# A change to a kernel

A Trainium2 kernel in raw Bass. Each change is traced through the code before it is run; then its result is given, and at the end why.

## The inputs

From the reference program:

~~~python
D_MODEL = 1024
BATCH = 1
SEQ = 256
DEPTH = 2
GRID_W = 64
HEAD_DIM = 128
ATTN_WIDTH = D_MODEL
N_HEADS = ATTN_WIDTH // HEAD_DIM
N_KV_HEADS = 2
GROUP = N_HEADS // N_KV_HEADS
KV_WIDTH = N_KV_HEADS * HEAD_DIM
Q_BLOCK = 128
ROPE_THETA = 10000.0
ROPE_HALF = HEAD_DIM // 2
POOL_WINDOWS = (2, 4, 8, 16)
N_POOL_GROUPS = 4
POOL_WIDTH = D_MODEL // 2
POOL_GROUP_DIM = POOL_WIDTH // N_POOL_GROUPS
IN_COLS = ATTN_WIDTH + 2 * KV_WIDTH + POOL_WIDTH + 2 * D_MODEL
N_PEER_HEADS = 8
PEER_QUERY_DIM = 512
SUBKEY_DIM = PEER_QUERY_DIM // 2
N_KEYS = 128
N_EXPERTS = N_KEYS * N_KEYS
PEER_TOPK = 16
TOKEN_BLOCK = 128
N_ADA = 6
EPS = 1e-6
CTX_LEN = 256
N_HEADS_2 = 16
HEAD_DIM_2 = D_MODEL // N_HEADS_2
D_FF = 2816
N_MIXERS = 2
NA_KH_MAX = 8
NA_KW = 16
NA_QC = 16
NA_KBW = 2 * NA_KW
CONV_W = 3
ROPE_BASE = 10000.0
N_MOD = 9
N_NA_LAYERS = (DEPTH + N_MIXERS - 1) // N_MIXERS
N_CONV_LAYERS = DEPTH // N_MIXERS
DN_ALPHA = (2.0 * DEPTH) ** 0.25
LN_EPS = 1e-6
def setup_inputs(seed=0):
    out = dict(first_inputs(seed))
    for name, value in second_inputs(seed + 1).items():
        if name != "x":
            out[name + "_2"] = value
    return out
def setup_inputs(seed=0):
    import zlib
    import numpy as np
    out = dict(_drawn_inputs(seed))
    spreads = {}
    factors = {'ada_b': 3.935,
     'norm_mix_w': 3.745,
     'q_norm_w': 8.0,
     'k_norm_w': 8.0,
     'pool_scale': 4.09,
     'norm_ffn_w': 2.795,
     'ctx_2': 200.0,
     'ada_b_2': 4.44,
     'na_rpb_2': 64.0,
     'c_ctx_2': 8.0}
    for name, (base, spread) in spreads.items():
        noise = np.random.default_rng([zlib.crc32(name.encode()), seed]).standard_normal(out[name].shape)
        drawn = base * np.exp(spread * noise) if base else spread * noise
        out[name] = jnp.asarray(drawn.astype(out[name].dtype))
    for name, factor in factors.items():
        out[name] = (out[name] * factor).astype(out[name].dtype)
    return out
~~~

## The kernel

This version passes the check below. Parts that the changes do not touch are left out, as marked.

~~~python
from collections import namedtuple
import numpy as np
import concourse.bass as bass
from concourse import mybir
from concourse.alu_op_type import AluOpType as ALU
F32 = mybir.dt.float32
F32R = mybir.dt.float32r
U32 = mybir.dt.uint32
ACT = mybir.ActivationFunctionType
AX = mybir.AxisListType
P = 128
D = 1024
KT = D // P
T = 256
TT = T // P
DEPTH = 2
GRID_W = 64
EPS = 1e-6
HEADS, KV_HEADS, HEAD_DIM = 8, 2, 128
# ... lines 20 to 22 left out
ROW_UNITS = 12
# ... lines 24 to 26 left out
HEADS2, HEAD_DIM2 = 16, 64
# ... lines 28 to 50 left out
        at = (8, 9, 11, 12, 13, 15, 16, 18, 20, 23, 25, 28, 30) if l == 0 else \
# ... lines 52 to 74 left out
def plan():
# ... lines 76 to 103 left out
    add("na_o", KT, True)
# ... lines 105 to 131 left out
    for name, units, split, source, groups in rows:
        before = ROW_UNITS if name.startswith("w_in") else 0
        out[name] = Stage(name, units, split, source, place[name, 0], s, r, g - before)
# ... lines 135 to 147 left out
def operands_made():
# ... lines 149 to 152 left out
    order += [(name, KT) for name in ("ffn.0.0", "ffn.0.0.x", "kv_ctx", "qkv", "na_o", "ffn.0.1", "ffn.1.0", "conv_in",
# ... lines 154 to 159 left out
BOUNDARIES = ("na_o", "ffn.0.1", "ffn.1.0", "conv_o", "ffn.1.1")
NORM_OF = {"na_o": (0, 1), "ffn.0.1": (0, 2), "ffn.1.0": (1, 0), "conv_o": (1, 1), "ffn.1.1": (1, 2)}
def column_places():
    at, out = 0, {}
# ... lines 164 to 167 left out
TABLES = [("ident", P), ("iota", P), ("cos1", T), ("sin1", T), ("inv_count", POOL_GROUPS * T),
          ("cos2", T), ("sin2", T), ("cos2_q", T), ("sin2_q", T), ("swap2", P), ("mask", GRID_W)]
def table_places():
    at, out = 0, {}
# ... lines 172 to 183 left out
        self.at = {}
    def __call__(self, name, k=1):
        self.at[name] = self.at.get(name, 0) + k
        return self.at[name]
def build(nc, ctx, stream, columns, tables, x_in, ctx_in, rpb, c_rows, norm_rows, head_rows, h_spill, c_spill, gate_spill, out):
    stages, order, place, spans, folded_units, fold_at, _ = plan()
    fold_after = folds_after()
    made = operands_made()
# ... lines 192 to 195 left out
    def sem(name):
        return ctx.enter_context(nc.semaphore(name))
    X = sb("X", [P, KT, T])
    XHL = sb("XHL", [P, KT, 2, T], F32R)
    XH, XL = XHL[:, :, 0, :], XHL[:, :, 1, :]
# ... lines 201 to 215 left out
    c_rows_at = side[:, 0:2 * D]
    c_query = side[:, 0:D].rearrange("p (n w) -> p n w", w=D // 2)
# ... lines 218 to 223 left out
    ident = sb("ident", [P, P])
# ... lines 225 to 230 left out
        at = 72 * DEPTH if side else 72 * l
# ... lines 232 to 236 left out
    c_kept = sb("c_kept", [P, 2, D // 2])
    small = sb("small", [P, 64])
    UNREAD = 62
    XT = X[:, :, :].rearrange("p k t -> p (k t)").rearrange("p (n w) -> p n w", w=D)
# ... lines 241 to 244 left out
    def stat(at, n=1):
        return small[:, at:at + n]
    TOTAL, LOCAL, SPREAD, APART, BETWEEN, MEAN, VARIANCE, DEVIATION, INVERSE, OFFSET = (0, 4, 8, 12, 14, 16, 18, 20, 22, 24)
    banks = [ctx.enter_context(nc.psum_tensor(f"bank{i}", [P, 512], F32)) for i in range(8)]
    def A(at, n):
        return arena[:, at:at + n]
    def tiles(at, n, w=T):
# ... lines 252 to 255 left out
        at = col_at[name][0]
# ... lines 257 to 266 left out
    QUERY, SCORES, REPL, CAND, CREPL, EQ, PICK = 0, 8192, 12288, 14336, 16384, 18432, 20480
    VALS, IDXU, IDXF = 22528, 22784, 23040
    TOPV, TOPU, TOPA, TOPB, TMPU = 23296, 23424, 23552, 23680, 24192
    CHOICES = 24320
    CANDIDATES = 4 * TOPK + 4 * (TOPK - 4)
    DECODE, DECODED = 25088, 25088 + 5 * P
    CTX, BIAS, X2, TAB2, RMS2 = 0, 2048, 10240, 14336, 16128
# ... lines 274 to 279 stand in the diff
    GATED, SQUARED = 12288, 14336
    X2HL = in_arena("X2HL", [P, KT, 2, T], X2, F32R)
    first_pair = (XH, XL, XHL[:, :, :, :].rearrange("p k two t -> p k (two t)"))
    second_pair = (X2HL[:, :, 0, :], X2HL[:, :, 1, :], X2HL[:, :, :, :].rearrange("p k two t -> p k (two t)"))
    pool_pair = (in_arena("pool_h", [P, POOL_GROUPS, T], POOLX, F32R)[:, :, :],
                 in_arena("pool_l", [P, POOL_GROUPS, T], POOLX + POOL_GROUPS * T, F32R)[:, :, :])
    merged_pair = (in_arena("merged_h", [P, KT, T], MERGED, F32R)[:, :, :],
# ... lines 287 to 293 left out
    def heads_of(at, tt, keys=False):
        first = at + tt * TOKEN_HEADS
        return A(first + D, KV_HEADS * HEAD_DIM) if keys else A(first, D)
# ... lines 297 to 305 left out
    c_experts = tiles(SUMS + D, 2, D // 2)
    unread_experts, unread_ffn = tiles(SUMS, 2, D // 2), tiles(QT, 2, D // 2)
    token_sums = tiles(SUMS, TT, D)
# ... lines 309 to 314 left out
    def norm_row(n, which, half):
        at = NORM_ROWS[n] + D * which + HALF * half
# ... lines 317 to 343 left out
    xh_ready = sem("xh_ready")
    xl_ready = sem("xl_ready")
# ... lines 346 to 349 left out
    dve_step = sem("dve_step")
# ... lines 351 to 358 left out
    roped = sem("roped")
    gates_sig = sem("gates_sig")
    scores_ready = sem("scores_ready")
    negmax_ready = sem("negmax_ready")
    exp_done = sem("exp_done")
    probs_ready = sem("probs_ready")
# ... lines 365 to 370 stand in the diff
    sum_turned = sem("sum_turned")
    route_scores = sem("route_scores")
    route_evacuated = sem("route_evacuated")
    top_shifted = sem("top_shifted")
    top_exp = sem("top_exp")
    choices_ready = sem("choices_ready")
# ... lines 377 to 433 left out
    def ctx_tile_at(j, late):
        k, rest = divmod(j - late - CTX_FROM, 3)
# ... lines 436 to 441 left out
    def _(sp):
# ... lines 443 to 455 left out
        sp.dma_start(c_kept[:, :, :], c_rows[0, :, :].rearrange("p (n w) -> p n w", w=D // 2)).then_inc(c_loaded, 16)
# ... lines 457 to 516 left out
    def _(pool):
        pool.dma_start(X[:, :, :], x_in).then_inc(x_loaded, 16)
        pool.dma_start(cols[:, :], columns).then_inc(prepared, 16)
        pool.dma_start(ident[:, :], tables[:, tab_at["ident"][0]:tab_at["ident"][0] + P]).then_inc(prepared, 16)
        pool.dma_start(iota[:, :], tables[:, tab_at["iota"][0]:tab_at["iota"][0] + P]).then_inc(prepared, 16)
        pool.memset(mean_d[:, :], 1.0 / D).then_inc(constants_set, 1)
# ... lines 523 to 526 left out
        for n in range(2):
            pool.dma_start(c_rows_at[:, n * D:(n + 1) * D], c_rows[1 + n, :, :]).then_inc(rows_loaded, 16)
        for l in range(DEPTH):
# ... lines 530 to 534 left out
            if l == 0:
                pool.wait_ge(c_ready, 2)
                for n in range(2):
                    pool.dma_start(c_spill[n, :, :], c_rows_at[:, n * D:(n + 1) * D]).then_inc(c_stored, 16)
                pool.wait_ge(c_stored, 32)
            else:
                pool.wait_ge(scores_ready, HEADS * l + 1)
                pool.dma_start(c_query, c_spill[0, :, :].rearrange("p (n w) -> p n w", w=D // 2))\
                    .then_inc(query_c_loaded, 16)
                pool.dma_start(c_experts, c_spill[0, :, :].rearrange("p (n w) -> p n w", w=D // 2))\
                    .then_inc(experts_c_loaded, 16)
                pool.wait_ge(folded, folds_by("fold1.1", 47))
                pool.dma_start(c_kept[:, :, :], c_spill[1, :, :].rearrange("p (n w) -> p n w", w=D // 2))\
# ... lines 548 to 554 left out
        for k in range(KT):
            if k >= 2:
                pool.wait_ge(xl_ready, made["ffn.0.0"] - KT + k - 1)
            pool.dma_start(HS[:, k % 2, :], ctx_in[:, k, :]).then_inc(ctx_staged[k % 2], 16)
        pool.wait_ge(xl_ready, made["ffn.0.0"])
        pool.wait_ge(gate_done, KEYS * DEPTH)
        pool.dma_start(c_ffn, c_spill[0, :, :].rearrange("p (n w) -> p n w", w=D // 2)).then_inc(ffn_c_loaded, 16)
# ... lines 562 to 564 left out
        for qb in range(TT):
            for r2 in range(2):
                row = 2 * qb + r2
                dst = arena[64 * r2:64 * r2 + 64, BIAS + qb * HEADS2 * T:BIAS + (qb + 1) * HEADS2 * T]
                pool.dma_start(dst.rearrange("p (h r) -> p h r", h=HEADS2),
# ... lines 570 to 572 left out
        for n, name in enumerate(("ffn.0.0.x", "qkv")):
            pool.wait_ge(xl_ready, made[name])
# ... lines 575 to 581 left out
        def load_gate(n, name=None, units=(0, 0)):
# ... lines 583 to 585 left out
            for part, k in enumerate(units):
# ... lines 587 to 589 left out
                pool.dma_start(A(GATE_SPREAD, D)[:, at], gate_spill[n:n + 1, at].broadcast_to([P, HALF]))\
                    .then_inc(gate_loaded, 16)
        def load_norm(n, name, units):
            for part, k in enumerate(units):
                beside(name, k)
                which, quarter = divmod(part, 4)
                at = slice(T * quarter, T * (quarter + 1))
                pool.dma_start(A(NORM_ROWS[n] + D * which, D)[:, at],
# ... lines 598 to 610 left out
    def _(act):
# ... lines 612 to 614 left out
        def hi(st, k, i=0, per=0):
            s, q = st.s + k, place[st.name, k]
            for half in range(2):
# ... lines 618 to 621 left out
                act.activation(wh[:, n % 4, :], raw[:, q % 4, HALF * half:HALF * (half + 1)],
                               ACT.Copy).then_inc(hi_ready, 1)
# ... lines 624 to 655 left out
        def second_part(at):
            def evacuate(k, bank, released):
                act.activation(arena[:, bass.ds(at + k * T, T)], bank[:, T:2 * T], ACT.Copy).then_inc(parts_copied, 1)
            return evacuate
        def to_arena(at, func=ACT.Copy, scale=1.0):
# ... lines 661 to 664 left out
        def pairs(st, nin, func, hooks=None, then=None, opened=False):
# ... lines 666 to 674 left out
            def second_parts(j):
# ... lines 676 to 680 left out
                act.activation(AG[:, j % 2, :], banks[4 + (st.g + j) % 2][:, T:2 * T], ACT.Copy).then_inc(parts_copied, 1)
                group_done(st, j * per if j else 1)
                act.activation(AP_[:, j % 2, :], banks[6 + (st.g + j) % 2][:, T:2 * T], ACT.Copy).then_inc(parts_copied, 1)
# ... lines 684 to 720 left out
        def operand(ks, source, shift=None, pair=first_pair):
            for k in ks:
                act.wait_ge(m_ready, seen("m_ready"))
                if shift is None:
                    act.activation(pair[0][:, k, :], source[:, k, :], ACT.Copy).then_inc(xh_ready, 1)
                else:
                    act.activation(pair[0][:, k, :], source[:, k, :], ACT.Identity, bias=shift(k)).then_inc(xh_ready, 1)
# ... lines 728 to 735 left out
        def take_table(func):
            act.activation(small[:, UNREAD:UNREAD + 1], eps[:, 0:1], func)
        def token_root(bank, func, dst, updates=0):
# ... lines 739 to 742 left out
        def copy_sum(st):
            for half in range(2):
                sum_closed(act, st, half)
                act.activation(token_sums[:, 0, HALF * half:HALF * (half + 1)], banks[half][:, :],
                               ACT.Copy).then_inc(sum_copied[0], 1)
# ... lines 748 to 754 left out
        for l in range(DEPTH):
# ... lines 756 to 781 left out
            def normed_heads(tt, heads):
                for h in heads:
                    source = banks[6 + tt][:, (h - HEADS) * P:(h - HEADS + 1) * P] if h >= HEADS else \
                        banks[2 * tt + h // 4][:, (h % 4) * P:(h % 4 + 1) * P]
                    act.activation(A(PROJ + tt * TOKEN_HEADS + h * P, P), source, ACT.Copy,
# ... lines 787 to 799 left out
            for tt in range(TT):
                square_heads(tt, banks[6 + tt], D, KV_HEADS * HEAD_DIM)
            for tt in range(TT):
                act.activation(A(VN, 2 * T).rearrange("p (g n w) -> p g n w", g=KV_HEADS, w=P)[:, :, tt, :],
                               banks[6 + tt][:, T:2 * T].rearrange("p (g w) -> p g w", w=P),
                               ACT.Copy).then_inc(first_values, 1)
# ... lines 806 to 820 left out
            for c in range(5):
                act.wait_ge(head_turned, 5 * l + c + 1)
                act.activation(A(ROPED + 512 * c, 512), banks[TURN_BANKS[c]][:, :], ACT.Copy).then_inc(roped, 1)
# ... lines 824 to 830 left out
            def exps(h):
# ... lines 832 to 834 left out
                for qb in range(TT):
                    if hh >= 2:
                        act.wait_ge(transposed, hh - 1)
                    act.activation(A(PR + (h % 2) * 512 + qb * T, T), banks[HEAD_BANKS[h % 4]][:, qb * T:(qb + 1) * T],
                                   ACT.Exp, bias=small[:, o + 2 + qb:o + 3 + qb], scale=softmax_scale,
                                   accum_out=small[:, o + 4 + qb:o + 5 + qb]).then_inc(exp_done, 1)
# ... lines 841 to 846 left out
            for h in range(HEADS):
                hh = l * HEADS + h
                act.wait_ge(transposed, hh + 1)
                if hh >= 2:
                    act.wait_ge(pv_done, hh - 1)
                act.activation(A(PT + (h % 2) * 512, 512), banks[6 + h % 2][:, :], ACT.Copy).then_inc(pt_copied, 1)
                if h + 2 < HEADS:
                    exps(h + 2)
                act.wait_ge(pv_done, hh + 1)
                act.activation(XH[:, h, :], banks[2 + h % 2][:, 0:T], ACT.Copy).then_inc(xh_ready, 1)
# ... lines 857 to 871 left out
            for c in range(4):
                if c == 3:
                    hi(U, 0)
                for tt in range(TT):
# ... lines 876 to 879 left out
                    act.activation(A(SCORES + tt * LISTS * KEYS + c * 512, 512), banks[6 + tt][:, :],
                                   ACT.Copy).then_inc(route_evacuated, 1)
            def row_highs(j, i=0):
# ... lines 883 to 885 left out
                act.activation(AH[:, j % 2, :], AP_[:, j % 2, :], ACT.Copy).then_inc(row_high, 1)
            first = l * BATCHES
            for u in range(KEYS):
# ... lines 889 to 893 left out
                for b in batches_of(u):
                    act.wait_ge(unweighted_ready, first + b + 1)
                    act.wait_ge(onehots_free, first + b + 1)
                    for n in range(BATCH):
                        t = BATCH * b + n
                        last = act.activation(by_weight[:, b % 2, n * P:(n + 1) * P], unweighted[:, n * P:(n + 1) * P],
                                              ACT.Copy, scale=routed[:, 2, t:t + 1])
# ... lines 901 to 905 left out
                for b in batches_of(u - 2):
# ... lines 907 to 909 left out
                    act.activation(A(b * HOT, HOT), banks[b % 2][:, :], ACT.Copy).then_inc(gate_banks_free, 1)
# ... lines 911 to 921 left out
            for j in range(2 + unrolled // 4 * 4, KEYS):
# ... lines 923 to 925 left out
                if k is not None:
                    act.wait_ge(m_ready, seen("m_ready"))
                    act.activation(XH[:, k, :], HS[:, k % 2, :], ACT.Copy).then_inc(xh_ready, 1)
# ... lines 929 to 932 left out
        ctx_tiles, modul, rms = tiles(CTX, KT), tiles(TMP, KT), A(RMS2, T)
# ... lines 934 to 940 left out
        def order_gate(n):
            act.wait_ge(gate_loaded, 32 * (n + 1))
            act.activation(A(GATE_ROW, D).rearrange("p (k w) -> p k w", w=P),
                           A(GATE_SPREAD, D).rearrange("p (w k) -> p k w", k=KT), ACT.Copy).then_inc(gate_ready, 1)
        def token_statistics(n):
# ... lines 946 to 950 left out
            act.activation(stat(DEVIATION, TT), stat(VARIANCE, TT), ACT.Sqrt, bias=eps[:, 0:1],
                           scale=1.0 / D).then_inc(deviation_ready, 1)
        def boundary(n):
            token_statistics(n)
            act.wait_ge(inverse_ready, n + 1)
            part = XT[:, 0, T:D]
            act.activation(part, part, ACT.Identity, bias=stat(OFFSET), scale=stat(INVERSE)).then_inc(normed_first, 1)
            def round_tile(k):
# ... lines 959 to 962 left out
                act.activation(XH[:, k, :], modul[:, k, :], ACT.Copy).then_inc(xh_ready, 1)
# ... lines 964 to 984 left out
        def values(st, tokens):
            group_done(st, st.units - 1)
            for tt in range(TT):
                for half in range(2):
                    act.activation(A(VNAT + (tokens + tt) * D + HALF * half, HALF), banks[2 * tt + half][:, :],
                                   ACT.Copy).then_inc(v_ready, 1)
# ... lines 991 to 1008 left out
        product(st, None, 16, 24, then=stages["na_o"])
        values(st, 0)
        before = DEPTH * HEADS
        def exps2(n):
            act.wait_ge(negmax_ready, before + n + 1)
            if n >= 2:
                act.wait_ge(transposed, before + 2 * (n - 2) + 2)
            o = 8 * (n % 4)
            for i in range(2):
                act.activation(A(PR2 + (n % 2) * 1024 + i * 512, 512), banks[PAIR_BANKS[n % 2] + i][:, :], ACT.Exp,
# ... lines 1019 to 1025 stand in the diff
        for n in range(HEADS2):
            for i in range(2):
                act.wait_ge(transposed, before + 2 * n + i + 1)
                if n >= 2:
                    act.wait_ge(pv_done, before + n - 1)
                act.activation(A(PT2 + (n % 2) * 1024 + i * 512, 512), banks[2 + i][:, :],
# ... lines 1032 to 1040 stand in the diff
        product(stages["na_o"], then=stages["ffn.0.1"], both=True)
        boundary(0)
        pairs(stages["ffn.0.1"], 2, ACT.Silu, {18: lambda: order_gate(1)}, then=stages["ffn.1.0"], opened=True)
        take_table(ACT.Sqrt)
        hi(stages["ffn.1.0"], 1)
        boundary(1)
        pairs(stages["ffn.1.0"], 2, ACT.Silu, {18: lambda: order_gate(2)}, then=stages["conv_in"], opened=True)
# ... lines 1048 to 1064 left out
    def _(dve):
        seen = Seen()
        steps = Steps()
        tt_op = dve.tensor_tensor
        MUL, ADD, SUB = ALU.mult, ALU.add, ALU.subtract
# ... lines 1070 to 1073 left out
        def lo(st, k, i=0, per=0):
            s, q = st.s + k, place[st.name, k]
            for half in range(2):
                n = 2 * s + half
                dve.wait_ge(hi_ready, n + 1 + 2 * per * i)
                tt_op(wl[:, n % 4, :], raw[:, q % 4, HALF * half:HALF * (half + 1)], wh[:, n % 4, :].bitcast(F32),
                      SUB).then_inc(lo_ready, 1)
            if (st.name, k) in fold_after:
                fold(st.name, *fold_after[st.name, k])
        def fold(host, name, n):
            q = place[name, n]
            if name == "fold2":
                l, at = divmod(n, 72)
# ... lines 1087 to 1095 left out
            unit = raw[:, q % 4, :].rearrange("p (n w) -> p n w", w=D // 2)
# ... lines 1097 to 1141 left out
        def pairs(st, nin, combine, hooks=None, then=None, opened=False):
# ... lines 1143 to 1159 left out
            def middle(j, i, body):
# ... lines 1161 to 1177 left out
                tt_op(AL[:, j % 2, :], AP_[:, j % 2, :], AH[:, j % 2, :].bitcast(F32), SUB).then_inc(act_ready, 1)
# ... lines 1179 to 1209 left out
        def rest(ks, source, shift=None, pair=first_pair):
            for k in ks:
                dve.wait_ge(xh_ready, seen("xh_ready"))
                high = pair[0][:, k, :].bitcast(F32)
                if shift is None:
                    tt_op(pair[1][:, k, :], source[:, k, :], high, SUB).then_inc(xl_ready, 1)
                else:
                    dve.scalar_tensor_tensor(pair[1][:, k, :], source[:, k, :], shift(k), high, ADD,
                                             SUB).then_inc(xl_ready, 1)
# ... lines 1219 to 1251 left out
        def stream_sum(st, factor, view, semaphore):
            for half in range(2):
                sum_closed(dve, st, half)
                dve.tensor_copy(token_sums[:, 1, HALF * half:HALF * (half + 1)], banks[2 + half][:, :])\
                   .then_inc(sum_copied[1], 1)
            for k in range(KT):
                if k % 2 == 0:
                    dve.wait_ge(sum_turned, seen("sum_turned"))
                dve.scalar_tensor_tensor(view[:, k, :], turned_sum(k), factor(k), view[:, k, :], MUL,
                                         ADD).then_inc(semaphore, 1)
        def rest_of_head(k):
            dve.wait_ge(xh_ready, seen("xh_ready"))
            tt_op(XL[:, k, :], banks[6 + k % 2][:, 0:T], XH[:, k, :].bitcast(F32), SUB).then_inc(xl_ready, 1)
        def modulation(l, base, n, side):
            return second_mod(l, base + 8 * n, base + 8 * (n + 1), side)
        def operand_coefficients(l, base, side, weight, bias=None):
            step(dve.tensor_scalar(coef[:, 0, :], modulation(l, base, 1, side), 1.0, None, ADD))
            settle()
            if bias is not None:
                step(tt_op(coef[:, 1, :], column(bias, 0, KT), coef[:, 0, :], MUL))
                settle()
                step(tt_op(coef[:, 1, :], coef[:, 1, :], modulation(l, base, 0, side), ADD))
# ... lines 1274 to 1281 left out
        for l in range(DEPTH):
# ... lines 1283 to 1436 left out
            tt_op(pm, pm, u, SUB).then_inc(pool_ready, 1)
# ... lines 1438 to 1448 left out
            def maxes(h):
# ... lines 1450 to 1452 left out
                step(dve.reduce_max(small[:, o:o + 2], banks[HEAD_BANKS[h % 4]][:, :].rearrange("p (q k) -> p q k", q=TT), AX.X))
                settle()
                dve.tensor_scalar(small[:, o + 2:o + 4], small[:, o:o + 2], -softmax_scale, None, MUL)\
                   .then_inc(negmax_ready, 1)
            def normalise(h):
                hh = l * HEADS + h
                o = (h % 4) * 8
                dve.wait_ge(exp_done, 2 * (hh + 1))
                step(dve.reciprocal(small[:, o + 6:o + 8], small[:, o + 4:o + 6]))
                settle()
                for qb in range(TT):
                    p = A(PR + (h % 2) * 512 + qb * T, T)
                    dve.tensor_scalar(p, p, small[:, o + 6 + qb:o + 7 + qb], None, MUL).then_inc(probs_ready, 1)
# ... lines 1466 to 1486 left out
            for h in range(HEADS):
# ... lines 1488 to 1491 left out
                dve.wait_ge(xh_ready, seen("xh_ready"))
                tt_op(XL[:, h, :], banks[2 + h % 2][:, 0:T], XH[:, h, :].bitcast(F32), SUB).then_inc(xl_ready, 1)
# ... lines 1494 to 1517 left out
            for tt in range(TT):
# ... lines 1519 to 1578 left out
                tt_op(tiles(RW, PEER_HEADS, TOPK), topv, topv[:, :, 0:1].broadcast_to([P, PEER_HEADS, TOPK]),
                      SUB).then_inc(top_shifted, 1)
# ... lines 1581 to 1619 left out
            for tt in range(TT):
                dve.wait_ge(top_exp, seen("top_exp"))
                w3 = tiles(CHOICES + 384 * tt + 256, PEER_HEADS, TOPK)
                step(dve.reduce_sum(small[:, 0:PEER_HEADS], w3, AX.X))
                settle()
                step(dve.reciprocal(small[:, 8:8 + PEER_HEADS], small[:, 0:PEER_HEADS]))
                settle()
                tt_op(w3, w3, small[:, 8:16].unsqueeze(2).broadcast_to([P, PEER_HEADS, TOPK]),
# ... lines 1628 to 1658 left out
            def row_lows(j, i=0):
# ... lines 1660 to 1662 left out
                tt_op(AL[:, j % 2, :], AP_[:, j % 2, :], AH[:, j % 2, :].bitcast(F32), SUB).then_inc(row_ready, 1)
# ... lines 1664 to 1684 left out
            for j in range(2 + unrolled // 4 * 4, KEYS):
# ... lines 1686 to 1696 left out
                if k is not None:
                    dve.wait_ge(xh_ready, seen("xh_ready"))
                    tt_op(XL[:, k, :], HS[:, k % 2, :], XH[:, k, :].bitcast(F32), SUB).then_inc(xl_ready, 1)
# ... lines 1700 to 1703 left out
        ctx_tiles, modul, rms = tiles(CTX, KT), tiles(TMP, KT), A(RMS2, T)
# ... lines 1705 to 1720 left out
        def centre(view, tile_wise=True):
            dve.wait_ge(stat_ready, seen("stat_ready"))
            for k in range(KT):
                tt_op(view[:, k, :], view[:, k, :], banks[6][:, 0:T], SUB).then_inc(centred, 1)
# ... lines 1725 to 1771 left out
        def masked(n):
            dve.wait_ge(bias_loaded, 16 * TT * 2)
            part = A(BIAS, TT * HEADS2 * T).rearrange("p (n c) -> p n c", c=GRID_W)[:, n * eighth:(n + 1) * eighth, :]
            step(tt_op(part, part, spread(mask, eighth), ADD))
        eighth = TT * HEADS2 * ROWS // 8
# ... lines 1777 to 1799 left out
        def rope2(at, cos, sin, c, n):
            x = tiles(at + 512 * c, 2)
            step(tt_op(tiles(TMP, 2), x, spread(cos, 2), MUL))
# ... lines 1803 to 1807 left out
            tt_op(x, x, tiles(TMP, 2), ADD).then_inc(roped, 1)
# ... lines 1809 to 1813 left out
        for c, (a, b) in enumerate(((18, 20), (20, 21), (21, 23), (23, 24))):
            rope2(KTL, cos2, sin2, c, 4 + c)
            update_view((4 + c,))
            product(st, None, a, b, then=stages["na_o"])
        before = DEPTH * HEADS
        def maxes2(n):
            t, qb = divmod(n, 2)
            o = 8 * (n % 4)
            for i in range(2):
                bank = banks[PAIR_BANKS[n % 2] + i]
                dve.wait_ge(scores_ready, before + 2 * n + i + 1)
                step(tt_op(bank[:, 0:T], bank[:, 0:T], A(BIAS + (qb * HEADS2 + 2 * t + i) * T, T), ADD))
            for i in range(2):
                dve.wait_ge(dve_step, steps.n - 1)
# ... lines 1828 to 1852 stand in the diff
            operand_coefficients(next_l, next_base, 0, f"ln_g.{l}.{which}", f"ln_b.{l}.{which}")
        def lo_half(st, k, half):
            n, q = 2 * (st.s + k) + half, place[st.name, k]
            dve.wait_ge(hi_ready, n + 1)
            tt_op(wl[:, n % 4, :], raw[:, q % 4, HALF * half:HALF * (half + 1)], wh[:, n % 4, :].bitcast(F32),
                  SUB).then_inc(lo_ready, 1)
        def token_sums_closed(st, n):
# ... lines 1860 to 1897 left out
            step(tt_op(stat(APART, TT), stat(LOCAL, TT), stat(LOCAL + TT, TT), SUB))
# ... lines 1899 to 1913 left out
        def boundary(st, n, then):
# ... lines 1915 to 1919 left out
            for tt, a, b in ((0, 0, T), (1, 0, T), (1, T, D)):
# ... lines 1921 to 1957 left out
        def ffn(name, l, which, n, then, after=None):
# ... lines 1959 to 1971 left out
        product(stages["na_o"], None, then=stages["ffn.0.1"])
        boundary(stages["na_o"], 0, stages["ffn.0.1"])
# ... lines 1974 to 2048 left out
    def _(pe):
# ... lines 2050 to 2059 left out
        def tile(st, k, i, per, out, pair):
            awaited = st.name in made and k == 0 and per == 0
            for half in range(2):
                n = 2 * (st.s + k) + half
                pe.wait_ge(lo_ready, n + 1 + 2 * per * i)
                for kk in range(4):
                    kt = 4 * half + kk
                    if awaited:
                        pe.wait_ge(xl_ready, made[st.name] - KT + kt + 1)
                    last = three(out, n, P * kk, P * (kk + 1), pair[0][:, kt, :], pair[1][:, kt, :], kt == 0,
                                 kt == KT - 1)
                last.then_inc(halves_free, 1)
        def merged_passes(out, n, a, b, pair, kt):
            high, both = pair[0][:, kt, :], pair[2][:, kt, :]
            if kt < KT - 1:
                pe.matmul(out, wh[:, n % 4, a:b], both, start=kt == 0, stop=False, skip_group_check=True)
# ... lines 2076 to 2085 left out
        def merged_opening(st, outs, pair):
            for half in range(2):
                pe.wait_ge(lo_ready, 2 * (st.s + 1) + half + 1)
                for kk in range(4):
                    kt = 4 * half + kk
                    pe.wait_ge(xl_ready, made[st.name] - KT + kt + 1)
                    for c in range(2):
                        last = merged_passes(outs[c], 2 * (st.s + c) + half, P * kk, P * (kk + 1), pair, kt)
                        if kk == 3 and (half or c == 0):
                            last.then_inc(halves_free, 1 + (half and c))
        def opening(st, outs, pair, shared):
            for half in range(2):
                pe.wait_ge(lo_ready, 2 * (st.s + 1) + half + 1)
                for kk in range(4):
                    kt = 4 * half + kk
                    pe.wait_ge(xl_ready, made[st.name] - KT + kt + 1)
                    for c in range(2):
                        last = three(outs[c], 2 * (st.s + c) + half, P * kk, P * (kk + 1), pair[0][:, kt, :],
                                     pair[1][:, kt, :], kt == 0 and not (shared and c), kt == KT - 1 and not
# ... lines 2105 to 2107 left out
        def product(st, a=0, b=None, pair=first_pair, opened=False, merged=False):
            b = st.units if b is None else b
            def one(k, i, per):
# ... lines 2111 to 2114 left out
                elif merged:
                    pe.wait_ge(xl_ready, made[st.name])
# ... lines 2117 to 2160 left out
        def query_rows(st):
            for k in range(KT):
                pe.wait_ge(xl_ready, made[st.name] - KT + k + 1)
# ... lines 2164 to 2172 left out
        def key_rows(st):
            for k in range(KT):
                n = 2 * (st.s + KT) + k
                pe.wait_ge(lo_ready, n + 1)
                for tt in range(TT):
                    out, at = banks[6 + tt][:, :], slice(tt * P, (tt + 1) * P)
                    pe.matmul(out, XH[:, k, at], wh[:, n % 4, :], start=k == 0, stop=False)
                    pe.matmul(out, XH[:, k, at], wl[:, n % 4, :], start=False, stop=False)
                    last = pe.matmul(out, XL[:, k, at], wh[:, n % 4, :], start=False, stop=k == KT - 1)
                last.then_inc(halves_free, 1)
        def value_rows(st, a, b, pair):
            for k in range(a, b):
                kt = k - (st.units - KT)
                for half in range(2):
                    n = 2 * (st.s + k) + half
                    pe.wait_ge(lo_ready, n + 1)
                    for tt in range(TT):
                        out, at = banks[2 * tt + half][:, :], slice(tt * P, (tt + 1) * P)
                        high, low = pair[0][:, kt, at], pair[1][:, kt, at]
                        pe.matmul(out, high, wh[:, n % 4, :], start=kt == 0, stop=False)
                        pe.matmul(out, high, wl[:, n % 4, :], start=False, stop=False)
                        last = pe.matmul(out, low, wh[:, n % 4, :], start=False, stop=kt == KT - 1)
# ... lines 2195 to 2242 left out
        def turn_sum():
            for half in range(2):
# ... lines 2245 to 2247 left out
                for o in range(4 * half, 4 * half + 4):
                    for tt in range(TT):
                        last = pe.transpose(turned_sum(o)[:, tt * P:(tt + 1) * P], token_sums[:, tt, o * P:(o + 1) * P],
                                            ident[:, :])
# ... lines 2252 to 2265 left out
        for l in range(DEPTH):
# ... lines 2267 to 2274 left out
            for c in range(5):
                for h in (2 * c, 2 * c + 1):
                    for tt in range(TT):
                        last = pe.transpose(banks[TURN_BANKS[c]][:, (h % 2) * T + tt * P:(h % 2) * T + (tt + 1) * P],
                                            A(ROT + tt * TOKEN_HEADS + h * P, P), ident[:, :])
# ... lines 2280 to 2290 left out
            def scores(h):
                for qb in range(TT):
                    last = pe.matmul(banks[HEAD_BANKS[h % 4]][:, qb * T:(qb + 1) * T], A(ROPED + h * T + qb * P, P),
                                     A(ROPED + (8 + h // 4) * T, T), start=True, stop=True)
                last.then_inc(scores_ready, 1)
            def begin_projection(kt):
                st = stages[f"attn_o.{l}"]
                n = 2 * st.s + kt // 4
                if kt == 0:
                    pe.wait_ge(exp_done, 2 * HEADS * l + 2 * (HEADS - 3))
                    pe.wait_ge(lo_ready, 2 * st.s + 2)
                for k in (kt, kt + 1):
                    pe.wait_ge(xl_ready, made[st.name] - HEADS + k + 1)
                    last = three(banks[4 + st.g % 2][:, 0:T], n, P * (k % 4), P * (k % 4 + 1), first_pair[0][:, k, :],
                                 first_pair[1][:, k, :], k == 0, k == KT - 1)
                if kt % 4 == 2:
                    last.then_inc(halves_free, 1)
            def turn_probs(h):
                hh = l * HEADS + h
                pe.wait_ge(probs_ready, 2 * (hh + 1))
                if h >= 2:
                    pe.wait_ge(pt_copied, hh - 1)
                for qb in range(TT):
                    for kt in range(TT):
                        last = pe.transpose(banks[6 + h % 2][:, kt * T + qb * P:kt * T + (qb + 1) * P],
                                            A(PR + (h % 2) * 512 + qb * T + kt * P, P), ident[:, :])
# ... lines 2317 to 2323 left out
            for k in range(POOL_GROUPS):
                pe.wait_ge(xl_ready, made[st.name] - POOL_GROUPS + k + 1)
# ... lines 2326 to 2329 left out
            for h in range(HEADS):
                hh = l * HEADS + h
                if h + 3 < HEADS:
                    if h:
                        pe.wait_ge(exp_done, 2 * hh)
# ... lines 2335 to 2340 left out
                if h >= 2:
                    pe.wait_ge(xl_ready, made[f"attn_o.{l}"] - HEADS + h - 1)
                else:
                    pe.wait_ge(pool_gated, 4 * l + 3 + h)
                for kt in range(TT):
                    last = pe.matmul(banks[2 + h % 2][:, 0:T], A(VN + (h // 4) * T + kt * P, P),
                                     A(PT + (h % 2) * 512 + kt * T, T), start=kt == 0, stop=kt == TT - 1)
                last.then_inc(pv_done, 1)
# ... lines 2349 to 2382 left out
            for u in range(KEYS):
# ... lines 2384 to 2387 left out
                if u == TURN_AT:
                    for tt in range(TT):
                        pe.wait_ge(choices_ready, seen("choices_ready"))
                        for n in range(3):
                            last = pe.transpose(banks[tt][:, n * P:(n + 1) * P], A(CHOICES + 384 * tt + n * P, P),
                                                ident[:, :])
# ... lines 2394 to 2448 left out
        before = DEPTH * HEADS
        def scores2(n):
            t, qb = divmod(n, 2)
            at = t * T
            for keys, k_at in enumerate((KTL, KTC)):
                for i in range(2):
                    part = slice(64 * i, 64 * i + 64)
                    if n >= 2 and keys == 0:
                        pe.wait_ge(exp_done, 2 * before + 2 * (n - 2) + i + 1)
                    last = pe.matmul(banks[PAIR_BANKS[n % 2] + i][:, keys * T:(keys + 1) * T],
                                     arena[part, QT + at + qb * P:QT + at + (qb + 1) * P],
                                     arena[part, k_at + at:k_at + at + T], start=True, stop=True)
                    if keys:
# ... lines 2462 to 2468 stand in the diff
                    last = pe.transpose(banks[2 + i][:, kt * P:(kt + 1) * P],
                                        A(PR2 + (n % 2) * 1024 + i * 512 + kt * P, P), ident[:, :])
                last.then_inc(transposed, 1)
        def values2(n):
            t, qb = divmod(n, 2)
            if qb == 0 and t >= 2:
# ... lines 2475 to 2486 stand in the diff
        pe.wait_ge(roped, 5 * DEPTH + 8)
        pe.wait_ge(v_ready, 6)
        scores2(1)
        scores2(2)
        pe.wait_ge(v_ready, 8)
        turn_probs2(0)
        for n in range(HEADS2):
            if n + 3 < HEADS2:
                scores2(n + 3)
# ... lines 2496 to 2501 stand in the diff
                for half in range(2):
                    n = 2 * (st.s + k) + half
                    pe.wait_ge(lo_ready, n + 1)
                    for tt in range(TT):
                        out, at = banks[2 * tt + half][:, :], slice(tt * P, (tt + 1) * P)
                        high, low = XH[:, k, at], XL[:, k, at]
# ... lines 2508 to 2513 left out
        def boundary(n):
            pe.wait_ge(local_mean, len(CHUNKS) * n + 1)
            keep_busy(18, banks[4])
            for o in range(KT):
# ... lines 2518 to 2522 left out
                for tt in range(TT):
                    last = pe.transpose(turned_tile(n, o)[:, tt * P:(tt + 1) * P], XT[:, tt, o * P:(o + 1) * P],
                                        ident[:, :])
                if o % 2:
                    last.then_inc(pair_turned, 1)
        projection_rows(stages["na_o"], 0, KT - 1)
        pe.wait_ge(view_ready, 1 + 2 * KT)
        pe.wait_ge(xl_ready, made["na_o"])
        for tt in range(TT):
            for o in range(KT):
                last = pe.transpose(banks[4 + 2 * tt + o // 4][:, (o % 4) * P:(o % 4 + 1) * P],
                                    X[:, o, tt * P:(tt + 1) * P], ident[:, :])
        last.then_inc(base_turned, 1)
        projection_rows(stages["na_o"], KT - 1, KT)
# ... lines 2537 to 2550 left out
def shape_tables():
    at, n = table_places()
# ... lines 2553 to 2556 left out
    put("ident", np.eye(P, dtype=np.float32))
# ... lines 2558 to 2583 left out
    rope("2", HEAD_DIM2, 10000.0 ** (-np.arange(16) / 16))
    for name in ("cos2", "sin2"):
        a, w = at[name]
        put(name + "_q", out[:, a:a + w] * HEAD_DIM2 ** -0.5)
# ... lines 2588 to 2597 left out
def column_units(w):
    return w.reshape(D, -1, P).transpose(1, 2, 0)
def fill_stream(i):
# ... lines 2601 to 2603 left out
        at = stages[name].source
        stream[at:at + len(units)] = units
    for l in range(DEPTH):
        w, k_end = i["w_in"][l], HEADS * HEAD_DIM + 2 * KV_HEADS * HEAD_DIM
        put(f"w_in.{l}", np.concatenate([
            w[:, :D].reshape(KT, P, UNIT),
            w[:, D:k_end].reshape(KT // 2, 2, P, HALF).transpose(0, 2, 1, 3).reshape(KT // 2, P, UNIT),
# ... lines 2611 to 2634 left out
    at = stages["qkv"].source + 2 * KT
    stream[at:at + KT] = i["na_w_qkv_2"][0][:, 2 * D:].reshape(KT, P, UNIT)
    put("na_o", i["na_w_out_2"][0].reshape(KT, P, UNIT))
# ... lines 2638 to 2641 left out
    at, n = column_places()
# ... lines 2643 to 2663 left out
def skewed_bias(rpb):
    pad = GRID_W - NA_KW
    padded = np.zeros((HEADS2, RPB_H, RPB_W + 2 * pad), np.float32)
    padded[:, :, pad:pad + RPB_W] = rpb
    rows = [padded[:, :, GRID_W - 1 - qc:2 * GRID_W - 1 - qc] for qc in range(GRID_W)]
    return np.stack(rows).reshape(GRID_W, HEADS2, RPB_H * GRID_W)
def kernel(**inputs):
# ... lines 2671 to 2674 left out
    arrays = {
        "stream": fill_stream(i), "columns": fill_columns(i), "tables": shape_tables(),
        "x_t": transposed_tokens(i["x"]), "ctx_t": transposed_tokens(i["ctx_2"]), "rpb": skewed_bias(i["na_rpb_2"][0]),
        "c_rows": np.stack([np.tile(i[name].reshape(1, D), (P, 1)) for name in ("c", "c_2", "c_ctx_2")]),
# ... lines 2679 to 2684 left out
    out = nc.dram_tensor("out_t", (P, TT, D), F32, kind="ExternalOutput").ap()
    h_spill = nc.dram_tensor("h_spill", (KEYS, P, T), F32, kind="Internal").ap()
    c_spill = nc.dram_tensor("c_spill", (2, P, D), F32, kind="Internal").ap()
    gate_spill = nc.dram_tensor("gate_spill", (len(BOUNDARIES), D), F32, kind="Internal").ap()
# ... lines 2689 to 2692 left out
    return np.ascontiguousarray(y.transpose(1, 0, 2).reshape(T, D))[None]
~~~

## The check

Each version is built for the chip and then run in the instruction-level simulator with its race detector on. The run must end, and the outputs must be finite and agree with the reference within bounds. A version can fail by a data race, a semaphore race, a deadlock, NaN or inf, wrong values, a read of memory that it has not written, or a refusal by the build. The simulator fills memory that was never written with NaN and refuses most reads of bytes that still belong to an earlier tile.

## Change 1, to the kernel above

~~~diff
--- before.py
+++ after.py
@@ -274,6 +274,7 @@
     QT, KTL, KTC, TMP, VNAT = 16384, 18432, 22528, 26624, 28672
     ZSQ = VNAT
     PR2, PT2 = 10240, 12288
+    HEAD_TOKENS = TMP
     CONV, CU, CT = 16384, 2048, 4352
     GATE_ROW, GATE_SPREAD = 0, 1024
     NORM_ROWS = (22528, 24576, 28672, 30720, 6400)
@@ -365,6 +366,8 @@
     transposed = sem("transposed")
     pt_copied = sem("pt_copied")
     pv_done = sem("pv_done")
+    second_scaled = sem("second_scaled")
+    second_turned = sem("second_turned")
     pool_ready = sem("pool_ready")
     pool_gated = sem("pool_gated")
     sum_copied = [sem(f"sum_copied{i}") for i in range(TT)]
@@ -1019,7 +1022,7 @@
                                bias=small[:, o + 2 + i:o + 3 + i], scale=1.0,
                                accum_out=small[:, o + 4 + i:o + 5 + i]).then_inc(exp_done, 1)
         def head_pair_out(t):
-            act.wait_ge(pv_done, before + 2 * t + 2)
+            act.wait_ge(second_turned, 2 * t + 2)
             act.activation(XH[:, t, :], banks[6 + t % 2][:, 0:T], ACT.Copy).then_inc(xh_ready, 1)
         exps2(0)
         exps2(1)
@@ -1032,9 +1035,9 @@
                                ACT.Copy).then_inc(pt_copied, 1)
             if n + 2 < HEADS2:
                 exps2(n + 2)
-            if n % 2 == 0 and n:
+            if n % 2 and n > 1:
                 head_pair_out(n // 2 - 1)
-            if n == 9:
+            if n == 10:
                 order_gate(0)
         head_pair_out(KT - 1)
         take_table(ACT.Sqrt)
@@ -1828,25 +1831,36 @@
                 step(dve.reduce_max(small[:, o + i:o + i + 1], banks[PAIR_BANKS[n % 2] + i][:, :], AX.X))
             settle()
             dve.tensor_scalar(small[:, o + 2:o + 4], small[:, o:o + 2], -1.0, None, MUL).then_inc(negmax_ready, 1)
-        def normalise2(n):
+        def inverse2(n):
             o = 8 * (n % 4)
             dve.wait_ge(exp_done, 2 * before + 2 * n + 2)
             step(dve.reciprocal(small[:, o + 6:o + 8], small[:, o + 4:o + 6]))
+        def scaled2(n):
+            t, qb = divmod(n, 2)
+            o = 8 * (n % 4)
+            dve.wait_ge(pv_done, before + n + 1)
             settle()
+            if n >= 2:
+                dve.wait_ge(second_turned, n - 1)
             for i in range(2):
-                p = A(PR2 + (n % 2) * 1024 + i * 512, 512)
-                dve.tensor_scalar(p, p, small[:, o + 6 + i:o + 7 + i], None, MUL).then_inc(probs_ready, 1)
+                at = T + qb * P + i * HEAD_DIM2
+                dve.tensor_scalar(A(HEAD_TOKENS + (n % 2) * P + i * HEAD_DIM2, HEAD_DIM2),
+                                  banks[6 + t % 2][:, at:at + HEAD_DIM2], small[:, o + 6 + i:o + 7 + i], None,
+                                  MUL).then_inc(second_scaled, 1)
         maxes2(0)
         maxes2(1)
-        normalise2(0)
+        inverse2(0)
         maxes2(2)
         for n in range(HEADS2):
             if n + 1 < HEADS2:
-                normalise2(n + 1)
+                inverse2(n + 1)
             if n + 3 < HEADS2:
                 maxes2(n + 3)
-            if n % 2 == 0 and n:
+            if n:
+                scaled2(n - 1)
+            if n % 2 and n > 1:
                 rest_of_head(n // 2 - 1)
+        scaled2(HEADS2 - 1)
         rest_of_head(KT - 1)
         add_bias(0, 2, 48, 72)
         def coefficients(l, which, next_l, next_base):
@@ -2462,7 +2476,7 @@
                         last.then_inc(scores_ready, 1)
         def turn_probs2(n):
             for i in range(2):
-                pe.wait_ge(probs_ready, 2 * before + 2 * n + i + 1)
+                pe.wait_ge(exp_done, 2 * before + 2 * n + i + 1)
                 if n:
                     pe.wait_ge(pt_copied, 2 * 8 + 2 * (n - 1) + i + 1)
                 for kt in range(4):
@@ -2475,12 +2489,18 @@
                 pe.wait_ge(xl_ready, made["na_o"] - KT + t - 1)
             for i in range(2):
                 pe.wait_ge(pt_copied, 2 * 8 + 2 * n + i + 1)
-            for kt in range(4):
-                for i in range(2):
-                    last = pe.matmul(banks[6 + t % 2][64 * i:64 * i + 64, qb * P:(qb + 1) * P],
-                                     A(VNAT + kt * D + (2 * t + i) * HEAD_DIM2, HEAD_DIM2),
-                                     A(PT2 + (n % 2) * 1024 + i * 512 + kt * P, P), start=kt == 0, stop=kt == 3)
+            for i in range(2):
+                at = T + qb * P + i * HEAD_DIM2
+                for kt in range(4):
+                    last = pe.matmul(banks[6 + t % 2][:, at:at + HEAD_DIM2],
+                                     A(PT2 + (n % 2) * 1024 + i * 512 + kt * P, P),
+                                     A(VNAT + kt * D + (2 * t + i) * HEAD_DIM2, HEAD_DIM2), start=kt == 0, stop=kt == 3)
             last.then_inc(pv_done, 1)
+        def turn_head(n):
+            t, qb = divmod(n, 2)
+            pe.wait_ge(second_scaled, 2 * n + 2)
+            pe.transpose(banks[6 + t % 2][:, qb * P:(qb + 1) * P], A(HEAD_TOKENS + (n % 2) * P, P),
+                         ident[:, :]).then_inc(second_turned, 1)
         pe.wait_ge(roped, 5 * DEPTH + 5)
         scores2(0)
         value_rows(stages["qkv"], 23, 24, second_pair)
@@ -2496,6 +2516,9 @@
             if n + 1 < HEADS2:
                 turn_probs2(n + 1)
             values2(n)
+            if n:
+                turn_head(n - 1)
+        turn_head(HEADS2 - 1)
         def projection_rows(st, a, b):
             for k in range(a, b):
                 pe.wait_ge(xl_ready, made[st.name] - KT + k + 1)
~~~

### Trace

1. The hunks, in order.
- `HEAD_TOKENS = TMP`: arena columns 26624 to 26879.
- New semaphores `second_scaled`, `second_turned`.
- ACT `head_pair_out` waits on `second_turned` instead of `pv_done`.
- ACT loop: `head_pair_out` moves to odd n > 1, `order_gate(0)` to n == 10.
- DVE: `normalise2` splits into `inverse2` (reciprocal into `small`) and `scaled2` (reads `banks[6 + t % 2]` from column T, writes `HEAD_TOKENS`). The `probs_ready` increments go. `rest_of_head` moves to odd n.
- PE `turn_probs2` waits on `exp_done`.
- PE `values2` swaps operands and writes columns T upward. `turn_head` is new and writes columns 0 to 255.
- PE loop calls `turn_head(n - 1)` after `values2(n)`, then `turn_head(15)`.

2. Indices. `before` = 16, `KT` = 8, `divmod(n, 2)` gives (t, qb). Both n = 2t and n = 2t+1 use bank 6 + t % 2. For `values2`, `at` = 256 + 128qb + 64i: 256, 320 for even n, 384, 448 for odd n, ending at 512. The stationary operand is the 128×128 block of `PT2` (keys by queries), the moving one 64 columns of `VNAT`, so the output is 128 queries by 64 columns. The reciprocal is per query partition, which matches. `turn_head` turns 128 tokens by 128 features into columns `qb * P`, the layout `XH[:, t, :]` expects. All operands are fp32, and `tensor_scalar` takes one PSUM input with an SBUF pointer scalar, both legal.

3. Accumulation. The loop is i outer, kt inner, so group i = 0 closes before `start` of i = 1 clears the bank's bits. Clearing leaves data, and finished columns are only read afterwards. Each of the four ranges keeps its sum.

4. Is `scaled2(n)` kept apart from PE writes to the same bank? The Trainium skill, page "PSUM — Partial Sum Buffer", says two engines on one bank and quadrant collide even at disjoint columns, so guards must be per bank. Take n = 0:
- `scaled2(0)` waits `pv_done` ≥ 17, raised by the last matmul of `values2(0)`, then reads bank 6, columns 256 to 383, all partitions.
- PE trip 1 runs `scores2(4)`, `turn_probs2(2)`, `values2(1)`, which writes bank 6, columns 384 to 511.
- `values2(1)` waits only `pt_copied` ≥ 19, 20. The `xl_ready` wait needs `qb == 0 and t >= 2`. The wait on `second_scaled` ≥ 2 sits in `turn_head(0)`, after `values2(1)`.

5. Does a chain through other semaphores order them? DVE order: `maxes2(0)`, `maxes2(1)`, `inverse2(0)`, `maxes2(2)`; trip 0: `inverse2(1)`, `maxes2(3)`; trip 1: `inverse2(2)`, `maxes2(4)`, `scaled2(0)`.
- Before `values2(1)` PE has waited for `exp_done` ≥ 38 (`turn_probs2(2)`; `scores2(4)` asks the same). That is `exps2(2)`, which needs `negmax_ready` from `maxes2(2)`, earlier than `scaled2(0)`. So PE knows nothing of `scaled2(0)` finishing.
- In reverse, DVE before `scaled2(0)` has `pv_done` ≥ 17, `scores_ready` of `scores2(4)`, and `exp_done` ≥ 38. `scores2(4)` is issued before `values2(1)`. ACT issues `exps2(2)` in trip 0 after waits on `transposed` only. So DVE does not know `values2(1)` has finished.

The DVE read and the PE write on bank 6 are unordered. Timing makes overlap likely: `maxes2(4)` follows `scores2(4)` while PE runs eight transposes and then the eight matmuls of `values2(1)`.

6. Middle and last trips. `scaled2(6)` reads bank 7 (t = 3); `values2(7)` writes bank 7, knowing `exps2(8)` and so `maxes2(8)` from DVE trip 5, while `scaled2(6)` stands in trip 7. `scaled2(14)` and `values2(15)` repeat it on bank 7. Eight such pairs exist.

7. The other accesses to banks 6 and 7.
- `turn_head(0)` after `second_scaled` ≥ 2 writes bank 6 while `scaled2(1)` may read it? `scaled2(1)` waits `pv_done` ≥ 18, and `if n >= 2` skips the `second_turned` wait. `turn_head(0)` is issued right after `values2(1)`. For `scaled2(3)` the wait is `second_turned` ≥ 2, which is `turn_head(1)`, not `turn_head(2)`. In between stands `maxes2(n + 4)`: before `scaled2(1)` in trip 2 comes `maxes2(5)`, waiting on `scores2(5)`, issued after `turn_head(0)`. The Trainium skill, page "TensorE: Matmul & The Clock Gate", states matmuls complete in program order and a transpose is a matmul, so this closes while `n + 3 < HEADS2`. For `scaled2(13)` (trip 14) the last is `maxes2(15)`, whose scores come in PE trip 12, before `turn_head(12)`; `scaled2(13)` waits `second_turned` ≥ 12 only, so `turn_head(12)` on bank 6 is open. `scaled2(15)` against `turn_head(14)` on bank 7 is open likewise.
- `head_pair_out(0)` waits `second_turned` ≥ 2, after `turn_head(1)`, which followed both scalings of bank 6. `rest_of_head(0)` follows through `xh_ready`. `values2(4)` waits `xl_ready` for tile 0 before rewriting bank 6. That chain holds.

8. `HEAD_TOKENS`. Slot n % 2 is written by `scaled2(n)` and read by `turn_head(n)` after `second_scaled` ≥ 2n+2. The rewrite by `scaled2(n + 2)` waits `second_turned` ≥ n+1, which is `turn_head(n)`. The earlier `TMP` users in `rope2` end before `roped` ≥ 18, which PE awaits before `scores2(1)`; lines 1803 to 1807 are left out.

9. `small`. Slot `o = 8 * (n % 4)`: `inverse2(n)` writes o+6, `scaled2(n)` reads it after `settle()`, two trips later, and `inverse2(n + 4)` comes after that. `exps2(n + 4)` rewrites o+4 after `maxes2(n + 4)`, which follows `inverse2(n)` and a `settle()`. With `normalise2` gone, `PR2` is written by ACT alone, read under `exp_done`, and reused under the `transposed` wait.

10. Deadlock and counts. `turn_head(0)` needs `scaled2(0)`, which needs `scores2(4)`, `exps2(2)`, `values2(0)`, all earlier on PE or reachable. `values2(4)` needs `rest_of_head(0)` in DVE trip 3, needing `head_pair_out(0)` in ACT trip 3 (`turn_head(1)`, PE trip 2), `scores2(6)` and `exps2(4)` (ACT trip 2). ACT trip 3 needs `transposed` of `turn_probs2(3)`, PE trip 2. No cycle appears. Odd n from 3 to 15 gives t = 0 to 6, plus the final 7: eight tiles, `second_turned` ends at 16. Each new semaphore has one incrementing engine.

11. Weighing. Layout, counts and SBUF reuse hold. The first fault met is step 5: `scaled2(0)` reading bank 6 while `values2(1)` writes it, unordered on every schedule, then the later pairs and the tail cases of step 7. The columns are disjoint, so the forecast rests on the bank rule; whether the detector tracks by bank the Trainium skill does not say, though the check names a PSUM bank conflict as a race. The forecast is a failure by data race.

Verdict before the run: it fails with a data race (chance of passing: 12 in 100).

### Result

The version failed with a data race.

~~~text
PsumBankConflict: PSUM bank conflict (core 0): DVE READ(bank6) and the earlier PE WRITE(bank6) both use PSUM bank 6, partitions 0-31, and nothing orders them: the earlier instruction is PE instruction #16930 and engine DVE is only synchronized with PE instructions through #16914.
Prior Instruction I-34160 :  PE Matmult out=[dt.float32@bank6_set+448:[[512, 128], [1, 64]]] in=[dt.float32@arena_set+31808:[[32768, 128], [1, 64]], dt.float32@arena_set+14208:[[32768, 128], [1, 128]]] start_tensor_calc=False stop_tensor_calc=True tile_size=(128, 128) tile_position=(0, 0)  update:S[pv_done]++1
Current Instruction I-17752 : DVE TensorScalarPtr wait:S[dve_step]>=873 out=[dt.float32@arena_set+26624:[[32768, 128], [1, 64]]] in=[dt.float32@bank6_set+256:[[512, 128], [1, 64]], dt.float32@small_set+6:[[64, 128], [1, 1]]] op0=AluOpType.mult reverse0=False op1=AluOpType.bypass reverse1=False apply_transpose=False is_tensor_scalar_addr=False is_scalar_tensor_tensor=False is_tensor_tensor_scan=False negate_second_output=False  update:S[second_scaled]++1
~~~

## Trying a fix

Step 5 found it: PE #16930 is the last matmul of `values2(1)` (bank6+448), and `scaled2(0)` reads bank6+256 knowing PE only through #16914. PE must await `second_scaled` before `values2(n)`. Calling `turn_head(n - 1)` first supplies that wait and closes step 7's tail pairs.

~~~diff
--- before.py
+++ after.py
@@ -2516,7 +2516,7 @@
             if n + 1 < HEADS2:
                 turn_probs2(n + 1)
-            values2(n)
             if n:
                 turn_head(n - 1)
+            values2(n)
         turn_head(HEADS2 - 1)
         def projection_rows(st, a, b):
~~~

`values2(n)` now follows the `second_scaled` wait of `turn_head(n - 1)`, and `pv_done` of `values2(n)` covers that transpose before `scaled2(n)` reads. The new risk is a deadlock: `scaled2(n - 1)` needs `scores2(n + 3)`, `exps2(n + 1)` and `values2(n - 1)`, all ahead of it, so no cycle appears. Counts and buffers stay the same. A hidden fault at left-out lines, such as the earlier use of `TMP`, remains possible. Chance of passing: 86 in 100.

The patched version passed the check.

The run confirms the moved call: no bank conflict, race or deadlock shows in the simulator, though the patched version was not run on a chip. It is a cure. At odd n the wait separates users of one bank. At even n from 2 to 14, `values2(n)` uses the other bank, so its wait for `scaled2(n - 1)` is more order than that conflict needs. The try's "must" is too strong: for the reported pair, `scaled2(0)` could instead wait until `values2(1)` has raised `pv_done` (not run). The forecast's doubt about `TMP` rested on left-out lines.

## Why change 1 failed

The rule is in the Trainium skill, "PSUM — Partial Sum Buffer": two engines must not use one bank and quadrant at the same time, even at disjoint columns. In the original kernel the bank's first reader, `head_pair_out`, waited for `before + 2 * t + 2`, after both `values2` calls. By that page a chip raises `PSUM_COLLISION` and can return wrong data to the reader when the accesses overlap in time (not run).

The trace in hindsight. The forecast of a data race was right. Steps 4 and 5 decided it; their counts (17, 19, 20, 38) recompute.

One phrase in step 5 is false: `exps2(2)` is issued "after waits on `transposed` only". It also waits for `negmax_ready` 19, which comes from DVE itself and leaves the finding intact.

The message settles step 11's doubt: the detector tracks by bank. Step 11's words that the check names a PSUM bank conflict as a race are false: the check as printed names a data race and a semaphore race and says nothing of PSUM banks. Step 5's "overlap likely" is a timing guess, not run.

The later pairs of step 6 and the tail cases of step 7 follow from the code, but no run shows them alone. The patched version orders them all by the same moved call. Step 8 rested on left-out lines of `rope2`; the passing run shows no conflict there.

To carry over. When a change adds or moves an access to a PSUM bank, list every access of another engine to the same bank and 32-partition quadrant, reads and writes alike and whatever the columns. Check that in each such pair one access waits for the other to complete, directly or through a chain of waits.
